# A change to a kernel

A Trainium2 kernel in raw Bass. Each change is traced through the code before it is run; then its result is given, and at the end why.

## The inputs

From the reference program:

~~~python
D_MODEL = 1024
BATCH = 1
SEQ = 256
DEPTH = 1
GRID_W = 64
CTX_LEN = 256
MIX_W = D_MODEL
F_GROUPS = 4
F_DIM = D_MODEL // 8
FOURIER_W = F_GROUPS * F_DIM
GDN_HEADS = 4
GDN_DK = D_MODEL // 8
GDN_DV = D_MODEL // 8
QK_W = GDN_HEADS * GDN_DK
V_W = GDN_HEADS * GDN_DV
IN_W = FOURIER_W + 2 * QK_W + 2 * V_W + 4 * GDN_HEADS
SHORT_CONV = 3
CHUNK = 64
D_FF = ((8 * D_MODEL // 3 + 127) // 128) * 128
EPS = 1e-6
DEPTH_2 = 2
Q_BLOCK = 128
ROPE_BASE = 10000.0
RET_HEADS = 4
RET_DK = 128
RET_DV = 256
RET_QK = RET_HEADS * RET_DK
RET_V = RET_HEADS * RET_DV
LRU_WIDTH = D_MODEL
LRU_BLOCKS = 8
LRU_BW = LRU_WIDTH // LRU_BLOCKS
CONV_W = 4
LRU_C = 8.0
FOX_HEADS = 8
FOX_DH = 128
FOX_W = FOX_HEADS * FOX_DH
D_FF_2 = 4 * D_MODEL
N_BRANCH = 3
SPLITS = (RET_QK, RET_QK, RET_V, RET_V, LRU_WIDTH, LRU_WIDTH, FOX_W, FOX_W, FOX_W, FOX_HEADS, N_BRANCH * D_MODEL)
D_IN = 2 * RET_QK + 2 * RET_V + 2 * LRU_WIDTH + 3 * FOX_W + FOX_HEADS + N_BRANCH * D_MODEL
def setup_inputs(seed=0):
    out = dict(first_inputs(seed))
    for name, value in second_inputs(seed + 1).items():
        if name != "x":
            out[name + "_2"] = value
    return out
def setup_inputs(seed=0):
    import zlib
    import numpy as np
    out = dict(_drawn_inputs(seed))
    spreads = {}
    factors = {'c_ctx': 3.913, 'conv_b_2': 3.066, 'lru_b_a_2': 38.095, 'lru_b_x_2': 8.0, 'ctx': 2.678}
    for name, (base, spread) in spreads.items():
        noise = np.random.default_rng([zlib.crc32(name.encode()), seed]).standard_normal(out[name].shape)
        drawn = base * np.exp(spread * noise) if base else spread * noise
        out[name] = jnp.asarray(drawn.astype(out[name].dtype))
    for name, factor in factors.items():
        out[name] = (out[name] * factor).astype(out[name].dtype)
    return out
~~~

## The kernel

This version passes the check below. Parts that the changes do not touch are left out, as marked.

~~~python
import math
from contextlib import ExitStack
import numpy as np
import concourse.bass as bass
from concourse import mybir
P = 128
D = 1024
KT = D // P
T = 256
TT = T // P
EPS = 1e-6
CH = 2048
# ... lines 13 to 26 left out
LAYERS = 2
# ... lines 28 to 30 left out
    at = 0
# ... lines 32 to 37 left out
    at = 0
# ... lines 39 to 44 left out
NV = VEC_FIRST + LAYERS * VEC_LAYER
C_ID, C_TRIU, C_ONES, C_OMEAN = 0, 128, 256, 384
N_COMMON = 512
# ... lines 48 to 51 left out
N_CU = max(N_CA, N_CB)
SW_AB, SW_FF, SW_WF = 0, 128, 256
N_SW = 768
def build_program(nc, io, layers=LAYERS):
    f32, f32r = mybir.dt.float32, mybir.dt.float32r
    ALU, ACT, AX = mybir.AluOpType, mybir.ActivationFunctionType, mybir.AxisListType.X
    total = N_LAYER + LAYER_CH * layers
    ADA_FIRST = 8
    ADA_N = 24 * (1 + layers) - ADA_FIRST
    ctx = ExitStack()
    with ctx:
        place = [16512]
        def room(nbytes):
            at = place[0]
            place[0] += nbytes
            assert place[0] <= 229344, place[0]
            return at
        def at(name, shape, offset, dt=f32):
            return nc.alloc_sbuf_tensor_at(name, shape, dt, offset=offset)
        def new(name, shape, dt=f32):
            n = 4
            for s in shape[1:]:
                n *= s
            return at(name, shape, room((n + 31) // 32 * 32), dt)
        raw = new("raw", [P, RAW, CH])
        w_hi = new("w_hi", [P, 2, CH], f32r)
        w_lo = new("w_lo", [P, 2, CH], f32r)
        x = new("x", [P, KT, T])
        F = [room(8192) for _ in range(4)]
        act_hi = [at(f"act_hi{i}", [P, KT, T], F[i], f32r) for i in range(2)]
        act_lo = [at(f"act_lo{i}", [P, KT, T], F[2 + i], f32r) for i in range(2)]
        R = [room(8192), room(8192)]
        ada_raw = at("ada_raw", [P, 2, CH], R[0])
        ada_acc = new("ada_acc", [P, 2, T])
        cc = new("consts_common", [P, N_COMMON])
        cu = new("consts_stage", [P, N_CU])
        vec = new("vectors", [P, NV])
        sw = new("small_weights", [P, N_SW])
        sw_hi = new("small_hi", [P, 256], f32r)
# ... lines 91 to 96 stand in the diff
        eps = new("eps", [P, 1])
        std = new("std", [P, T])
        rstd = new("rstd", [P, T])
        sm = new("smalls", [P, 12, 32])
        A = [room(8192) for _ in range(7)]
        print_left = 229344 - place[0]
        ident, triu, ones, omean = (cc[:, o:o + P] for o in (C_ID, C_TRIU, C_ONES, C_OMEAN))
        ps = ctx.enter_context(nc.psum_tensor("ps", [P, 8, 512], f32))
        sems = {}
        def S(name):
            if name not in sems:
                sems[name] = ctx.enter_context(nc.semaphore(name))
            return sems[name]
        for s in range(RAW):
            S(f"raw_loaded{s}")
        block = ctx.enter_context(nc.Block())
        class Order:
            def __init__(self, eng, name):
                self.eng, self.sem, self.n = eng, S(name), 0
            def mark(self, ins):
                ins.then_inc(self.sem, 1)
                self.n = self.n + 1
            def __call__(self, ins):
                self.mark(ins)
                self.eng.wait_ge(self.sem, self.n)
        def bc(ap, n):
            ap = ap.unsqueeze(len(ap.shape))
            return ap.to_broadcast(list(ap.shape[:-1]) + [n])
        def bmid(ap, n):
            ap = ap.unsqueeze(1)
            return ap.to_broadcast([ap.shape[0], n, ap.shape[2]])
        def flat(ap):
            s = ap.shape
            return ap if len(s) == 2 else ap.rearrange("p a b -> p (a b)") if len(s) == 3 else ap.rearrange("p a b c -> p (a b c)")
        def V(name, n=1, i=0, layer=None):
            o = V1[name] if layer is None else VEC_FIRST + layer * VEC_LAYER + VL[name]
            return vec[:, o + i:o + i + n]
        pre_kv = at("pre_kv", [P, 8, 2, T + 2], A[0])
        pre_q = at("pre_q", [P, 4, T + 2], A[0] + 16512)
        assert 16512 + 4 * 258 * 4 <= 24576
        uz = at("uz", [P, 8, T], A[3])
        y_kv = at("y_kv", [P, 8, 2, T], A[4])
        y_q = at("y_q", [P, 4, T], A[6])
        th_kv = at("th_kv", [P, 8, 2, T], A[0])
        th_q = at("th_q", [P, 4, T], A[0] + 16384)
        k_tok = at("k_tok", [P, 4, 4, P], F[0])
        v_tok = at("v_tok", [P, 4, 4, P], F[1])
        q_tok = at("q_tok", [P, 2, 4, P], F[2])
        sq_kq = at("sq_kq", [P, 16, P], A[0])
        sq_q = at("sq_q", [P, 8, P], A[1])
        kT = at("kT", [P, 4, 4, P], A[1])
        qT = at("qT", [P, 2, 4, P], F[2] + 4096)
        attnT = at("attnT", [P, 2, 2, 4, P], A[2])
        U = at("U", [P, 2, 4, 4, P], A[4])
        Bm = at("Bm", [P, 4, 4, P], A[0])
        Tm = at("Tm", [P, 4, 4, P], A[6])
        X = at("X", [P, 4, 4, P], F[3])
        dec = at("dec", [P, 2, 4, P], F[3])
        dem = at("dem", [P, 2, 4, P], F[3] + 4096)
        St = at("state", [P, 2, 4, P], A[0])
        o_tok = at("o_tok", [P, 2, 4, P], A[0] + 4096)
        Rm = at("Rm", [P, 2, 4, P], A[6])
        vn = at("vn", [P, 2, 4, P], A[6] + 4096)
        v2 = at("v2", [P, 2, 4, P], F[3])
        tmp_s = at("tmp_s", [P, 2, 4, P], F[3] + 4096)
        o_sq = at("o_sq", [P, 8, P], A[6])
        th_z = at("th_z", [P, 4, T], F[2])
        yfd = at("yfd", [P, 8, T], A[6])
        m1 = at("m1", [P, 4, 2, P], A[2])
        Z = at("Z", [P, 2, 4, 2, P], A[1])
# ... lines 167 to 173 stand in the diff
        y1 = at("y1", [P, KT, T], A[5])
        mid_hi1 = at("mid_hi1", [P, FB, T], A[0], f32r)
        mid_lo1 = at("mid_lo1", [P, FB, T], A[0] + FB * T * 4, f32r)
        ft = A[0] + 2 * FB * T * 4
        gpad = at("gpad", [P, 2, ROWS + 2, GRID_W + 2], ft)
        gacc = at("gacc", [P, 2, T], ft + 3168)
        gth = at("gth", [P, 2, T], ft + 3168 + 2048)
        gm = at("gm", [P, 2, T], ft + 3168 + 4096)
        assert ft + 3168 + 6144 <= A[6] + 8192
        y_down = at("y_down", [P, KT, T], F[0])
        sq_down = at("sq_down", [P, KT, T], F[2])
        s01 = at("s01", [P, 2 * KT, T], A[0])
        s0, s1 = s01[:, 0:KT, :], s01[:, KT:2 * KT, :]
        s2, s3, s4, s5, s6 = (at(f"s{i}", [P, KT, T], A[i]) for i in range(2, 7))
        s7, s8 = at("s7", [P, KT, T], R[0]), at("s8", [P, KT, T], R[1])
        a4, a5, a6 = s4, s5, s6
        vtok_f, vtok_r = at("vtok_f", [P, 2, D], A[2]), at("vtok_r", [P, 2, D], R[0])
        mlp_hi = at("mlp_hi", [P, 16, T], A[0], f32r)
        mlp_lo = at("mlp_lo", [P, 16, T], A[2], f32r)
        relu = at("relu", [P, 2, 512], A[6])
        rsq = at("rsq", [P, 2, 512], A[6] + 4096)
        fox_s = at("fox_s", [P, 8, 384], A[4])
        fox_pt = at("fox_pt", [P, 8, 384], A[0])
        MAT_BANK = (4, 1)
        J_OUT1, J_UP, J_DOWN = 10, 14, 36
        J_LAYER = 44
        def JL(o):
            return o if o <= L_LRU else o - 1
        LAYER_J = 92
        def loop_part(n0, count):
            k = count // 4 * 4 - (4 if n0 + count + 2 > total and count % 4 == 0 else 0)
            return k if k >= 8 else 0
        def source(e):
            return e if e < 4 else 4 + (e - 4) // 7 * 6 + ((e - 4) % 7 - ((e - 4) % 7 > 1))
        @block.sync
        def _(sp):
            sp.dma_start(vec[:, :], io["vecs"]).then_inc(S("vec_loaded"), 16)
            sp.dma_start(cc[:, :], io["consts_common"]).then_inc(S("x_loaded"), 16)
            sp.dma_start(xc[:, :, :], io["ctxT"]).then_inc(S("x_loaded"), 16)
            sp.dma_start(x[:, :, :], io["xT"]).then_inc(S("x_loaded"), 16)
            for m in range(ADA_FIRST):
                sp.dma_start(ada_first[m], io["ada"][m]).then_inc(S(f"ada_first{m}"), 16)
            def load(n, s):
                sp.dma_start(raw[:, s:s + 1, :], io["stream"][bass.ds(n, 1)].rearrange("a p n -> p a n"))\
                  .then_inc(S(f"raw_loaded{s}"), 16)
            load(0, 0)
            load(1, 1)
            sp.dma_start(sw[:, :], io["small_w"]).then_inc(S("small_loaded"), 16)
            sp.dma_start(cu[:, 0:N_CA], io["consts_a"]).then_inc(S("small_loaded"), 16)
            for s in range(2, RAW):
                load(s, s)
            rounds = total // RAW
            with sp.Fori(1, rounds) as i:
                for s in range(RAW):
                    sp.wait_ge(S("lo_ready"), i * RAW + (s - RAW + 1))
                    load(i * RAW + s, s)
            for n in range(rounds * RAW, total):
                sp.wait_ge(S("lo_ready"), n - RAW + 1)
                load(n, n % RAW)
            sp.wait_ge(S("x_new"), 2 * (2 + 2 * layers))
            sp.dma_start(io["out"], x[:, :, :]).then_inc(S("stored"), 16)
            sp.wait_ge(S("stored"), 16)
        @block.gpsimd
        def _(pool):
            order = Order(pool, "pool_order")
            def load(m, s):
                pool.dma_start(ada_raw[:, s:s + 1, :], io["ada"][bass.ds(m + ADA_FIRST, 1)].rearrange("a p n -> p a n"))\
                    .then_inc(S(f"ada_loaded{s}"), 16)
            def chunk(half, s, which, more):
                m = half * 2 + s
                order.n = m * 4
                pool.wait_ge(S(f"ada_loaded{s}"), half * 16 + 16)
                r = ada_raw[:, s, :].rearrange("p (k n) -> p k n", k=KT)
                order(nc.gpsimd.tensor_tensor(r, r, bc(cs[:, which, :], T), ALU.mult))
                order(nc.gpsimd.tensor_tensor(r[:, 0:4, :], r[:, 0:4, :], r[:, 4:8, :], ALU.add))
                order(nc.gpsimd.tensor_tensor(r[:, 0:2, :], r[:, 0:2, :], r[:, 2:4, :], ALU.add))
                if not (isinstance(half, int) and half == 0):
                    pool.wait_ge(S(f"ada_stored{s}"), half * 16)
                order(nc.gpsimd.tensor_tensor(ada_acc[:, s, :], r[:, 0, :], r[:, 1, :], ALU.add))
                pool.dma_start(io["ada_part"][bass.ds(m + ADA_FIRST, 1)].rearrange("a p n -> p a n"), ada_acc[:, s:s + 1, :])\
# ... lines 254 to 258 left out
            pool.wait_ge(S("cs_ready"), 1)
# ... lines 260 to 272 left out
            for L in range(layers):
# ... lines 274 to 276 left out
                pool.dma_start(ada_in[:, :, :], io["ada_part"][first:first + 16].rearrange("c p n -> p c n"))\
                    .then_inc(S("ada_layer"), 16)
                pool.wait_ge(S("mod_mm"), 4 + 2 * L)
                pool.dma_start(ada_in[:, 0:8, :], io["ada_part"][first + 16:first + 24].rearrange("c p n -> p c n"))\
                    .then_inc(S("ada_layer"), 16)
        @block.tensor
        def _(pe):
            mm, tr = nc.tensor.matmul, nc.tensor.transpose
            def mm3(out, ah, al, bh, bl, first, last):
                mm(out, ah, bh, start=first, stop=False)
                mm(out, ah, bl, start=False, stop=False)
                return mm(out, al, bh, start=False, stop=last)
# ... lines 289 to 315 left out
                def four(i, m):
                    for c in range(m):
                        begin(i + (n0 + c), i + (j0 + c), strict and isinstance(i, int) and i + c == 0)
                        fn((n0 + c) % 2, (j0 + c) % 2, s).then_inc(S("chunk_done"), 1)
                if count >= 8:
                    if strict:
                        four(0, 4)
                        with pe.Fori(1, count // 4) as i:
                            four(i * 4, 4)
                    else:
                        with pe.Fori(0, count // 4) as i:
                            four(i * 4, 4)
                    if count % 4:
                        four(count // 4 * 4, count % 4)
                else:
                    four(0, count)
            def deep_chunk(wp, bank, s, ready=None):
                for k in range(16):
                    if ready is not None and k >= 10 and k % 2 == 0:
                        pe.wait_ge(S("mlp_ready"), ready - 7 + k // 2)
                    last = mm3(ps[:, bank, 0:T], w_hi[:, wp, k * P:(k + 1) * P], w_lo[:, wp, k * P:(k + 1) * P],
                               mlp_hi[:, k, :], mlp_lo[:, k, :], k == 0, k == 15)
                return last
            def norm_half(k, sq, hf):
                pe.wait_ge(S("norm_sq"), 2 * k + hf + 1)
                for b in range(4 * hf, 4 * hf + 4):
                    last = mm(ps[:, 7, 0:T], omean, sq[:, b, :], start=b == 0, stop=b == KT - 1)
                if hf == 1:
                    last.then_inc(S("norm_ms"), 1)
            def norm(k, sq):
                norm_half(k, sq, 0)
                norm_half(k, sq, 1)
            def keep_warm(n, bank=6):
                for _ in range(n):
                    mm(ps[:, bank, :], ident, cc[:, :], start=True, stop=True)
            def mods(loads, src, first, count, col0, loaded="ada_in"):
                pe.wait_ge(S(loaded), 16 * loads)
                for c in range(first, first + count):
                    o = c % 2 * P
                    last = mm(ps[:, 5, col0 + c:col0 + c + 1], src[:, c // 2, o:o + P], ones[:, 0:1],
                              start=True, stop=True)
                last.then_inc(S("mod_mm"), 1)
            pe.wait_ge(S("x_loaded"), 3 * 16)
            norm(0, norm_sq1)
            pe.wait_ge(S("cs_ready"), 1)
# ... lines 361 to 372 stand in the diff
            pe.wait_ge(S("act_ready"), 4)
            job(feat_chunk, N_Q, 0, 2, 1)
            for c in range(4):
                n = N_KV + c
                begin(n, n)
                bank = n % 2 * 2
                if c == 0:
                    pe.wait_ge(S("evicted"), 2)
                feat_chunk(n % 2, bank, 0)
                feat_chunk(n % 2, bank + 1, 1).then_inc(S("chunk_done"), 1)
            pe.wait_ge(S("sw_lo"), 1)
            pe.wait_ge(S("small_loaded"), 2 * 16)
            for t in range(4):
                s, tt = t // 2, t % 2
                for k in range(KT):
                    last = mm3(ps[:, 7, t * 16:t * 16 + 16], act_hi[s][:, k, tt * P:tt * P + P],
                               act_lo[s][:, k, tt * P:tt * P + P], sw_hi[:, k * 16:k * 16 + 16],
                               sw_lo[:, k * 16:k * 16 + 16], k == 0, k == KT - 1)
            last.then_inc(S("ab_mm"), 1)
            job(feat_chunk, N_UZ, N_UZ, 4, 1, strict=True)
            pe.wait_ge(S("y_ready"), 1)
            groups = [("k", t) for t in range(4)] + [("v", t) for t in range(4)] + [("q", t) for t in range(2)]
            for g, (kind, t) in enumerate(groups):
                if g >= 3:
                    pe.wait_ge(S("tr_ev"), g - 2)
                for h in range(HEADS):
                    src = y_q[:, h, t * P:(t + 1) * P] if kind == "q" else \
                        y_kv[:, h + (4 if kind == "v" else 0), t // 2, t % 2 * P:t % 2 * P + P]
                    last = tr(ps[:, 4 + g % 3, h * P:(h + 1) * P], src, ident)
                last.then_inc(S("tr_mm"), 1)
            pe.wait_ge(S("kq_norm"), 1)
            pe.wait_ge(S("tr_ev"), 10)
            for g in range(6):
                if g >= 3:
                    pe.wait_ge(S("trb_ev"), g - 2)
                for h in range(HEADS):
                    src = k_tok[:, g, h, :] if g < 4 else q_tok[:, g - 4, h, :]
                    last = tr(ps[:, 4 + g % 3, h * P:(h + 1) * P], src, ident)
                last.then_inc(S("trb_mm"), 1)
# ... lines 412 to 414 left out
            for t in range(4):
                mm(ps[:, 7, t * 8:t * 8 + 4], triu, g_[:, t, 0:4], start=True, stop=True)
                mm(ps[:, 7, t * 8 + 4:t * 8 + 8], tril, g_[:, t, 4:8], start=True, stop=True)
                last = mm(ps[:, 7, 32 + t * 8:32 + t * 8 + 8], ones, g_[:, t, :], start=True, stop=True)
# ... lines 419 to 423 left out
            for d in range(2):
                for t in range(4):
# ... lines 426 to 429 left out
                    for h in range(HEADS):
                        mm(ps[:, bank, h * P:(h + 1) * P], kT[:, t, h, :], kT[:, t, h, :], start=True, stop=True)
                    if t >= 2:
                        for h in range(HEADS):
                            mm(ps[:, bank + 1, h * P:(h + 1) * P], kT[:, t, h, :], qT[:, t - 2, h, :], start=True, stop=True)
                    for h in range(HEADS):
                        col = d * 4 + h
                        last = mm(ps[:, bank + 2, h * P:(h + 1) * P], g_[:, t, col:col + 1].to_broadcast([P, P]),
# ... lines 438 to 442 left out
                for lvl in range(7):
# ... lines 444 to 447 left out
                    for g in range(4):
                        if lvl > 0:
                            pe.wait_ge(S("inv_u"), d * 28 + (lvl - 1) * 4 + g + 1)
                        for h in range(HEADS):
                            last = mm(ps[:, 4 + g, h * P:(h + 1) * P], Bm[:, g, h, :],
                                      ident if lvl == 0 else Tm[:, g, h, :], start=True, stop=True)
# ... lines 454 to 457 left out
                    for g in range(4):
                        pe.wait_ge(S("inv_x"), d * 24 + (lvl - 1) * 4 + g + 1)
                        for h in range(HEADS):
                            if lvl < 6:
                                mm(ps[:, 4 + g, h * 64:(h + 1) * 64], U[:, d, g, h, :], half(X[:, g, h, :], pcol),
                                   start=True, stop=True)
                            last = mm(ps[:, 4 + g, 256 + h * 64:256 + (h + 1) * 64], X[:, g, h, :],
# ... lines 465 to 468 left out
            for st in range(4):
                for d in range(2):
# ... lines 471 to 474 left out
                    for h in range(HEADS):
                        last = mm(ps[:, 4 + d, h * P:(h + 1) * P], kT[:, t, h, :], St[:, d, h, :], start=True, stop=True)
                    if t >= 2:
                        if st == 3:
                            pe.wait_ge(S("scan_o"), 2 * (d + 1))
                        for h in range(HEADS):
                            last = mm(ps[:, 6 + d, h * P:(h + 1) * P], qT[:, t - 2, h, :], St[:, d, h, :], start=True, stop=True)
                    last.then_inc(S("scan_p_mm"), 1)
                for d in range(2):
# ... lines 484 to 486 left out
                    for h in range(HEADS):
                        last = mm(ps[:, 4 + d, h * P:(h + 1) * P], U[:, d, t, h, :], Rm[:, d, h, :], start=True, stop=True)
                    last.then_inc(S("scan_w_mm"), 1)
                for d in range(2):
# ... lines 491 to 493 left out
                    for h in range(HEADS):
                        last = mm(ps[:, 4 + d, h * P:(h + 1) * P], k_tok[:, t, h, :], v2[:, d, h, :], start=True, stop=True)
                    if st >= 2:
                        pe.wait_ge(S("scan_o"), (st - 2) * 4 + d * 1 + 1)
                        for h in range(HEADS):
                            last = mm(ps[:, 6 + d, h * P:(h + 1) * P], attnT[:, d, t - 2, h, :], vn[:, d, h, :], start=True, stop=True)
# ... lines 500 to 503 left out
            for g in range(4):
                wf = sw[:, SW_WF + g * P:SW_WF + (g + 1) * P]
                o = g % 2 * T
                mm(ps[:, 4 + g // 2, o:o + P], CC, wf, start=True, stop=True)
                last = mm(ps[:, 4 + g // 2, o + P:o + T], SC, wf, start=True, stop=True)
            last.then_inc(S("four_mm"), 1)
            pe.wait_ge(S("four_ev"), 1)
            for t in range(2):
                for g in range(4):
                    last = mm(ps[:, 4 + t * 2 + g // 2, g % 2 * T:g % 2 * T + T], uz[:, g, t * P:(t + 1) * P],
# ... lines 514 to 516 left out
            for g in range(4):
                for t in range(2):
                    for m, base in enumerate((A_CL, A_SL)):
                        last = mm(ps[:, 4 + g // 2, g % 2 * T:g % 2 * T + T], Z[:, t, g, m, :],
# ... lines 521 to 523 left out
            for h in range(HEADS):
                for t in range(2):
                    last = tr(ps[:, 6 + h // 2, h % 2 * T + t * P:h % 2 * T + t * P + P], o_tok[:, t, h, :], ident)
# ... lines 527 to 569 left out
            for L in range(layers):
# ... lines 571 to 591 left out
                def cum():
                    pe.wait_ge(S("nlf_ready"), L + 1)
                    mm(ps[:, 7, 16:24], triu, nlf[:, 0, :], start=True, stop=True)
                    mm(ps[:, 7, 24:32], ones, nlf[:, 0, :], start=True, stop=False)
                    mm(ps[:, 7, 24:32], triu, nlf[:, 1, :], start=False, stop=True).then_inc(S("cum_mm"), 1)
                def fox_scores(h0):
# ... lines 598 to 600 left out
                    for h in range(h0, h0 + 4):
# ... lines 602 to 605 left out
                        mm(t0, q[:, 0:P], k[:, 0:P], start=True, stop=False)
                        mm(t0, nlf[:, 0, h:h + 1].to_broadcast([P, P]), triu, start=False, stop=True)
                        mm(t1, q[:, P:T], k, start=True, stop=False)
                        mm(t1, nlf[:, 0, h:h + 1].to_broadcast([P, P]), cc[:, C_TRIU:C_TRIU + T], start=False, stop=False)
                        mm(ps[:, bank, T:T + P], nlf[:, 1, h:h + 1].to_broadcast([P, P]), triu, start=False, stop=True)\
                            .then_inc(S("fox_s_mm"), 1)
                def fox_tr(h0):
                    if h0 == 0:
                        pe.wait_ge(S("fox_p"), L + 1)
                    for h in range(h0, h0 + 4):
# ... lines 616 to 618 left out
                        tr(ps[:, bank, 0:P], fox_s[:, h, 0:P], ident)
                        tr(ps[:, bank, P:2 * P], fox_s[:, h, P:2 * P], ident)
                        tr(ps[:, bank, 2 * P:3 * P], fox_s[:, h, 2 * P:3 * P], ident).then_inc(S("fox_t_mm"), 1)
                def fox_out():
                    pe.wait_ge(S("fox_t_ev"), L * 8 + 8)
                    for h in range(8):
                        o = h % 2 * T
                        v_ = vtok_f[:, :, h * P:(h + 1) * P]
                        mm(ps[:, 4 + h // 2, o:o + T], v_[:, 0, :], fox_pt[:, h, 0:T], start=True, stop=False)
                        last = mm(ps[:, 4 + h // 2, o + P:o + T], v_[:, 1, :], fox_pt[:, h, T:T + P], start=False, stop=True)
                    last.then_inc(S("fox_o_mm"), 1)
                def rope():
                    pe.wait_ge(S("fox_o"), L + 1)
                    for b in range(8):
                        last = mm(ps[:, 4 + b // 2, b % 2 * T:b % 2 * T + T], cu[:, B_PERM:B_PERM + P], s6[:, b, :],
                                  start=True, stop=True)
                    last.then_inc(S("rope_mm"), 1)
                def ret_scores():
                    pe.wait_ge(S("rope_done"), L + 1)
                    for h in range(HEADS):
                        for m in range(2):
                            last = mm(ps[:, 4 + h, m * T:(m + 1) * T], s6[:, 4 + h, m * P:(m + 1) * P], s6[:, h, :],
                                      start=True, stop=True)
                    last.then_inc(S("ret_s_mm"), 1)
                def ret_out():
                    pe.wait_ge(S("ret_p"), L + 1)
                    for t in range(2):
                        for h in range(HEADS):
                            out = ps[:, 4 + t * 2 + h // 2, h % 2 * T:h % 2 * T + T]
                            for m in range(t + 1):
                                last = mm(out, s1[:, h * 2 + m, t * P:(t + 1) * P], vtok_r[:, m, h * T:(h + 1) * T],
                                          start=m == 0, stop=m == t)
                    last.then_inc(S("ret_o_mm"), 1)
                def ret_tr():
# ... lines 653 to 655 left out
                    for b in range(8):
                        for t in range(2):
                            last = tr(ps[:, 4 + b // 2, b % 2 * T + t * P:b % 2 * T + t * P + P],
                                      o_[:, t, b // 2, b % 2 * P:b % 2 * P + P], ident)
# ... lines 660 to 717 left out
        def _(act):
            act_ = nc.scalar.activation
            def prep(n, s4, s2):
# ... lines 721 to 730 left out
                act_(w_hi[:, s2, :], raw[:, s4, :], ACT.Copy).then_inc(S("hi_ready"), 1)
            def evict(dst, bank, n_done, func=ACT.Copy, scale=1.0, src=None):
                act.wait_ge(S("chunk_done"), n_done + 1)
                act_(dst, ps[:, bank, :] if src is None else src, func, scale=scale).then_inc(S("evicted"), 1)
            def job(n0, j0, count, dst, func=ACT.Copy, scale=1.0, sl=slice(0, 512), hook=None):
                def four(i, m):
                    for c in range(m):
                        n = n0 + c + 2
                        if isinstance(i, int):
                            prep(i + n, (i + n) % RAW, (i + n) % 2)
                        else:
                            prep((i + n, i * (16 // RAW) + (n // RAW * 16 + 16)), n % RAW, n % 2)
                        if hook:
                            hook(i, c)
                        else:
                            evict(dst(i + c), (j0 + c) % 2, i + (n0 + c), func, scale, ps[:, (j0 + c) % 2, sl])
                looped = loop_part(n0, count)
                if looped:
                    with act.Fori(0, looped // 4) as i:
                        four(i * 4, 4)
                for r in range(looped, count, 4):
                    four(r, min(4, count - r))
            def square(src, sq, hf, sem, n):
                o = slice(4 * hf, 4 * hf + 4)
                act.wait_ge(S(sem), n)
                act_(sq[:, o, :], src[:, o, :], ACT.Square).then_inc(S("norm_sq"), 1)
            def norm(k, src, sq, first=None, second=None):
                if second is None:
                    for hf in range(2):
                        o = slice(4 * hf, 4 * hf + 4)
                        act_(sq[:, o, :], src[:, o, :], ACT.Square).then_inc(S("norm_sq"), 1)
                else:
                    if first is not None:
                        square(src, sq, 0, *first)
                    square(src, sq, 1, *second)
                act.wait_ge(S("norm_ms"), k + 1)
                act_(std[:, :], ps[:, 7, 0:T], ACT.Sqrt, bias=eps[:, :]).then_inc(S("norm_std"), 1)
            def split(e, src, hi):
                for hf in range(2):
                    act.wait_ge(S("split_src"), 2 * source(e) + hf + 1)
                    act_(hi[:, 4 * hf:4 * hf + 4, :], src[:, 4 * hf:4 * hf + 4, :], ACT.Copy).then_inc(S("split_hi"), 1)
            def load_ada(k, dst, first, count):
                last = first + count - ADA_FIRST
                for s in range(2):
                    act.wait_ge(S(f"ada_stored{s}"), (last + 1 - s) // 2 * 16)
                act.dma_start(dst[:, :, :], io["ada_part"][first:first + count].rearrange("c p n -> p c n")).then_inc(S("ada_in"), 16)
            act.wait_ge(S("vec_loaded"), 16)
            act_(cth[:, :], vec[:, 0:3 * KT], ACT.Tanh, scale=0.5).then_inc(S("c_tanh"), 1)
            act.wait_ge(S("eps_set"), 1)
# ... lines 780 to 786 stand in the diff
            prep(0, 0, 0)
            prep(1, 1, 1)
            split(1, norm_h1, act_hi[1])
            act.wait_ge(S("small_loaded"), 2 * 16)
            act_(sw_hi[:, :], sw[:, 0:256], ACT.Copy).then_inc(S("sw_hi"), 1)
            for c in range(2):
                n = N_Q + c
                prep(n + 2, (n + 2) % RAW, n % 2)
                act.wait_ge(S("chunk_done"), n + 1)
                if c == 0:
                    act.wait_ge(S("pads"), 3)
                act_(pre_q[:, 2 * c:2 * c + 2, 1:T + 1], ps[:, n % 2, :].rearrange("p (b t) -> p b t", b=2), ACT.Copy)\
                    .then_inc(S("evicted"), 1)
            for c in range(4):
                n = N_KV + c
                prep(n + 2, (n + 2) % RAW, n % 2)
                act.wait_ge(S("chunk_done"), n + 1)
                bank = n % 2 * 2
                act_(pre_kv[:, 2 * c:2 * c + 2, :, 1:T + 1],
                     ps[:, bank:bank + 2, :].rearrange("p s (b t) -> p b s t", b=2), ACT.Copy).then_inc(S("evicted"), 1)
            act.wait_ge(S("conv"), 1)
            act_(th_kv[:, :, :, :], y_kv[:, :, :, :], ACT.Tanh, scale=0.5)
            act_(th_q[:, :, :], y_q[:, :, :], ACT.Tanh, scale=0.5).then_inc(S("conv_tanh"), 1)
            job(N_UZ, N_UZ, 1, lambda i: flat(uz[:, 2 * i:2 * i + 2, :]))
            ab = sm[:, 0, :]
            act.wait_ge(S("ab_abs"), 1)
            act_(sm[:, 2, :], sm[:, 2, :], ACT.Tanh, scale=0.5)
            act_(sm[:, 3, :], sm[:, 3, :], ACT.Exp, scale=-1.0)
            act_(sm[:, 4, 0:8], V("a_log", 8), ACT.Exp).then_inc(S("ab_act"), 1)
            job(N_UZ + 1, N_UZ + 1, 3, lambda i: flat(uz[:, 2 * i + 2:2 * i + 4, :]))
            act.wait_ge(S("tr_ev"), 10)
            act_(sq_kq[:, :, :], k_tok[:, :, :, :].rearrange("p t h n -> p (t h) n"), ACT.Square)
            act_(sq_q[:, :, :], q_tok[:, :, :, :].rearrange("p t h n -> p (t h) n"), ACT.Square).then_inc(S("kq_sq"), 1)
            act.wait_ge(S("kq_ss"), 1)
            act_(sm[:, 5, 0:24], sm[:, 5, 0:24], ACT.Sqrt, scale=0.25, bias=eps[:, :]).then_inc(S("kq_std"), 1)
            for g in range(6):
                act.wait_ge(S("trb_mm"), g + 1)
                dst = kT[:, g, :, :] if g < 4 else qT[:, g - 4, :, :]
                act_(flat(dst), ps[:, 4 + g % 3, :], ACT.Copy).then_inc(S("trb_ev"), 1)
            act.wait_ge(S("gc_diff"), 1)
# ... lines 827 to 836 left out
            act_(m1[:, :, :, :].rearrange("p (a g) m n -> p a (g m n)", a=2), ps[:, 4:6, :], ACT.Copy).then_inc(S("four_ev"), 1)
            act.wait_ge(S("four_mm"), 2)
            act_(Z[:, :, :, :, :].rearrange("p t (a g) m n -> p (t a) (g m n)", a=2), ps[:, 4:8, :], ACT.Copy)\
# ... lines 840 to 842 left out
            act_(yfd[:, 0:4, :].rearrange("p (a b) t -> p a (b t)", a=2), ps[:, 4:6, :], ACT.Copy).then_inc(S("split_src"), 1)
# ... lines 844 to 851 left out
            def up_steps(i, c):
# ... lines 853 to 856 left out
                act_(gpad[:, s, 1:ROWS + 1, 1:GRID_W + 1],
                     ps[:, c % 4, T:2 * T].rearrange("p (r w) -> p r w", r=ROWS), ACT.Copy)
                act_(gacc[:, s, :], ps[:, c % 4, T:2 * T], ACT.Copy, scale=vec[:, bass.ds(e + (V1["dwc"] + 4 * FB), 1)])\
# ... lines 860 to 866 left out
            def up_silu(i, c):
# ... lines 868 to 871 left out
                act_(mid_hi1[:, bass.ds(i + (c - 1), 1), :], gm[:, s:s + 1, :], ACT.Copy).then_inc(S("mid_hi"), 1)
# ... lines 873 to 891 left out
            for L in range(layers):
                n0, j0 = N_LAYER + L * LAYER_CH, J_LAYER + L * LAYER_J
                ns, sp_ = 5 + 4 * L, 4 + 7 * L
                if L == 0:
                    act.dma_start(cu[:, 0:N_CB], io["consts_b"]).then_inc(S("consts_b"), 16)
# ... lines 897 to 922 left out
                def fox_tr(h0):
                    for h in range(h0, h0 + 4):
                        act.wait_ge(S("fox_t_mm"), L * 8 + h + 1)
                        act_(fox_pt[:, h, :], ps[:, 4 + h % 4, 0:384], ACT.Copy).then_inc(S("fox_t_ev"), 1)
                def fox_out():
                    act.wait_ge(S("fox_o_mm"), L + 1)
                    act_(s4[:, :, :].rearrange("p (a b) n -> p a (b n)", a=4), ps[:, 4:8, :], ACT.Copy).then_inc(S("fox_o"), 1)
                def fox_split():
                    act.wait_ge(S("fox_o"), L + 1)
                    for hf in range(2):
                        act_(act_hi[0][:, 4 * hf:4 * hf + 4, :], s4[:, 4 * hf:4 * hf + 4, :], ACT.Copy).then_inc(S("split_hi"), 1)
# ... lines 934 to 938 left out
                def ret_out():
                    act.wait_ge(S("ret_o_mm"), L + 1)
                    act_(s4[:, :, :].rearrange("p (a b) n -> p a (b n)", a=4), ps[:, 4:8, :], ACT.Copy).then_inc(S("ret_o"), 1)
# ... lines 942 to 1006 left out
                for hf in range(2):
                    n = n0 + L_MLP + 16 * hf
                    j = j0 + JL(L_MLP) + 16 * hf
                    def mlp_steps(i, c, n=n, j=j, hf=hf):
# ... lines 1011 to 1014 left out
                        act_(mlp_hi[:, bass.ds((i + c) * 2, 2), :], rsq[:, s, :].rearrange("p (b t) -> p b t", b=2), ACT.Copy)\
# ... lines 1016 to 1026 left out
        def _(dve):
            order = Order(dve, "dve_order")
            tt, ts, stt = nc.vector.tensor_tensor, nc.vector.tensor_scalar, nc.vector.scalar_tensor_tensor
            red = nc.vector.tensor_reduce
# ... lines 1031 to 1058 left out
            def split_lo(e, src, hi, lo):
                for hf in range(2):
                    o = slice(4 * hf, 4 * hf + 4)
                    dve.wait_ge(S("split_hi"), 2 * e + hf + 1)
                    tt(lo[:, o, :], src[:, o, :], hi[:, o, :].bitcast(f32), ALU.subtract).then_inc(S("act_ready"), 1)
            def modulate(k, e, src, dst, g, sh, hi, lo):
                marks = rs(k, src, dst)
                for b in range(KT):
                    if b % 4 == 0:
                        dve.wait_ge(S("dve_order"), marks[b // 4])
                    ins = ts(dst[:, b, :], dst[:, b, :], g[:, b:b + 1], sh[:, b:b + 1], ALU.mult, ALU.add)
                    if b % 4 == 3:
                        ins.then_inc(S("split_src"), 1)
                    else:
                        order.mark(ins)
                dve.wait_ge(S("split_src"), 2 * source(e) + 2)
                split_lo(e, dst, hi, lo)
            def residual(k, y, g):
                marks = rs(k, y, y)
                for b in range(KT):
                    if b % 4 == 0:
                        dve.wait_ge(S("dve_order"), marks[b // 4])
                    ins = stt(x[:, b, :], y[:, b, :], g[:, b:b + 1], x[:, b, :], ALU.mult, ALU.add)
                    if b % 4 == 3:
                        ins.then_inc(S("x_new"), 1)
                    else:
                        order.mark(ins)
            def softplus(dst, z, e, m, n):
                t1, t2 = sm[:, 11, 0:n], z
                order(ts(t1, e, 2.0, None, ALU.add))
                order(nc.vector.reciprocal(t1, t1))
                order(tt(t2, e, t1, ALU.mult))
                order(tt(t1, t2, t2, ALU.mult))
                order(ts(e, t1, 1.0 / 17, 1.0 / 15, ALU.mult, ALU.add))
                for odd in (13, 11, 9, 7, 5, 3, 1):
                    order(tt(e, e, t1, ALU.mult))
                    order(ts(e, e, 1.0 / odd, None, ALU.add))
                order(tt(e, e, t2, ALU.mult))
                order(stt(dst, e, 2.0, m, ALU.mult, ALU.add))
            nc.vector.memset(eps[:, :], EPS).then_inc(S("eps_set"), 1)
# ... lines 1099 to 1105 stand in the diff
            order(tt(mod_ctx[:, :], both[:, 1, :], V("b_ada", 16), ALU.add))
            tt(mod[:, 0:16], both[:, 0, :], V("b_ada", 16), ALU.add).then_inc(S("mods_done"), 1)
            dve.wait_ge(S("mods_done"), 1)
            order(stt(gs[:, 0, :], mod_ctx[:, 8:16], 1.0, V("g_pre_mix", KT), ALU.add, ALU.mult))
            order(stt(gs[:, 1, :], mod[:, 8:16], 1.0, V("g_pre_mix", KT), ALU.add, ALU.mult))
            dve.wait_ge(S("norm_sq"), 2)
            modulate(0, 0, xc, norm_h1, gs[:, 0, :], mod_ctx[:, 0:8], act_hi[0], act_lo[0])
            dve.wait_ge(S("act_ready"), 2)
            prep(0, 0, 0)
            prep(1, 1, 1)
            modulate(1, 1, x, norm_h1, gs[:, 1, :], mod[:, 0:8], act_hi[1], act_lo[1])
            dve.wait_ge(S("sw_hi"), 1)
            tt(sw_lo[:, :], sw[:, 0:256], sw_hi[:, :].bitcast(f32), ALU.subtract).then_inc(S("sw_lo"), 1)
            nc.vector.memset(pre_kv[:, :, :, 0:T + 2:T + 1], 0.0).then_inc(S("pads"), 1)
            nc.vector.memset(pre_q[:, :, 0:1], 0.0).then_inc(S("pads"), 1)
            nc.vector.memset(pre_q[:, :, T + 1:T + 2], 0.0).then_inc(S("pads"), 1)
            job(N_Q, 2)
            def conv_q():
                dve.wait_ge(S("evicted"), 2)
                for i in range(3):
                    for b in range(4):
                        w = V("conv", 1, i * 12 + b)
                        order.mark(ts(y_q[:, b, :], pre_q[:, b, 0:T], w, None, ALU.mult) if i == 0 else
                                   stt(y_q[:, b, :], pre_q[:, b, i:T + i], w, y_q[:, b, :], ALU.mult, ALU.add))
                    dve.wait_ge(S("dve_order"), order.n)
            def conv_kv(c):
                dve.wait_ge(S("evicted"), c + 3)
                for i in range(3):
                    for b in (2 * c, 2 * c + 1):
                        w = V("conv", 1, i * 12 + 4 + b)
                        y, src = y_kv[:, b, :, :], pre_kv[:, b, :, i:T + i]
                        ins = ts(y, src, w, None, ALU.mult) if i == 0 else stt(y, src, w, y, ALU.mult, ALU.add)
                        if b == 7 and i == 2:
                            ins.then_inc(S("conv"), 1)
                        else:
                            order.mark(ins)
                    dve.wait_ge(S("dve_order"), order.n)
            for c in range(4):
                job(N_KV + c, 1)
                if c == 0:
# ... lines 1146 to 1180 left out
            order(red(sm[:, 5, 0:16], sq_kq[:, :, :], AX, ALU.add))
            red(sm[:, 5, 16:24], sq_q[:, :, :], AX, ALU.add).then_inc(S("kq_ss"), 1)
# ... lines 1183 to 1219 left out
            for d in range(2):
# ... lines 1221 to 1225 left out
                for lvl in range(7):
# ... lines 1227 to 1231 left out
                    if lvl == 0:
# ... lines 1233 to 1236 left out
                        for g in range(4):
                            dve.wait_ge(S("inv_x_mm"), d * 28 + g + 1)
                            order(tt(Tm[:, g, :, :], ps[:, 4 + g, :].rearrange("p (h n) -> p h n", h=4), bmid(mask, 4), ALU.mult))
                            order.mark(tt(Tm[:, g, :, :], bmid(ident, 4), Tm[:, g, :, :], ALU.subtract))
                            tt(U[:, d, g, :, :], bmid(ident, 4), U[:, d, g, :, :], ALU.subtract).then_inc(S("inv_u"), 1)
# ... lines 1242 to 1292 left out
            red(sm[:, 5, 0:8], o_sq[:, :, :], AX, ALU.add).then_inc(S("o_ss"), 1)
# ... lines 1294 to 1333 left out
            def up_steps(i, c):
# ... lines 1335 to 1340 left out
                for at_, tap in enumerate((0, 1, 2, 3, 5, 6, 7, 8)):
                    src = gpad[:, s, tap // 3:tap // 3 + ROWS, tap % 3:tap % 3 + GRID_W]
                    w = vec[:, bass.ds(e + (V1["dwc"] + tap * FB), 1)]
# ... lines 1344 to 1381 left out
            for L in range(layers):
# ... lines 1383 to 1433 left out
                def fox_max():
                    dve.wait_ge(S("fox_s_ev"), L * 8 + 8)
                    dve.wait_ge(S("dve_order"), order.n)
                    order(red(sm[:, 7, 0:8], fox_s[:, :, 0:P], AX, ALU.max, negate=True))
                    order(red(sm[:, 7, 8:16], fox_s[:, :, P:3 * P], AX, ALU.max, negate=True))
# ... lines 1439 to 1462 left out
                def ret_mean():
                    dve.wait_ge(S("ret_o"), L + 1)
                    order(red(sm[:, 5, 0:8], s4[:, :, :], AX, ALU.add))
# ... lines 1466 to 1468 left out
                def ret_ss():
                    dve.wait_ge(S("ret_sq"), L + 1)
                    red(sm[:, 5, 0:8], s1, AX, ALU.add).then_inc(S("ret_ss"), 1)
# ... lines 1472 to 1638 left out
def _feat(w):
    k, n = w.shape
    c = w.reshape(k // P, P, n // P, P).transpose(2, 1, 0, 3)
    per = CH // (k // P * P)
    return c.reshape(-1, per, P, k // P * P).transpose(0, 2, 1, 3).reshape(-1, P, CH)
def _tok(w):
    n = w.shape[1]
    return w.reshape(KT, P, n // T, T).transpose(2, 1, 0, 3).reshape(-1, P, CH)
def _stream(a):
# ... lines 1648 to 1653 left out
    parts.append(down.transpose(0, 2, 1, 3).reshape(-1, P, CH))
    for L in range(LAYERS):
# ... lines 1656 to 1660 left out
        lru = np.concatenate([g("lru_w_a_2"), g("lru_w_x_2")]).transpose(1, 0, 2).reshape(1, P, CH)
# ... lines 1662 to 1680 left out
        at = VEC_FIRST + L * VEC_LAYER
# ... lines 1682 to 1687 left out
def arrays_of(inputs):
# ... lines 1689 to 1698 left out
    return {"xT": feat(a["x"]), "ctxT": feat(a["ctx"]), "stream": _stream(a), "ada": ada, "small_w": small,
            "vecs": _vectors(a), "consts_common": common, "consts_a": ca[:, :N_CA], "consts_b": cb[:, :N_CB]}
def kernel(**inputs):
# ... lines 1702 to 1705 left out
    io = {k: nc.dram_tensor(k, v.shape, mybir.dt.float32, kind="ExternalInput").ap() for k, v in arrays.items()}
    io["out"] = nc.dram_tensor("out", [P, KT, T], mybir.dt.float32, kind="ExternalOutput").ap()
    io["ada_part"] = nc.dram_tensor("ada_part", [24 * (1 + LAYERS), P, T], mybir.dt.float32).ap()
    build_program(nc, io)
    got = run_bass_kernel_spmd(nc, [arrays], core_ids=[0]).results[0]["out"]
    return np.ascontiguousarray(np.asarray(got).reshape(P, KT, T).transpose(2, 1, 0)).reshape(1, T, D)
~~~

## The check

Each version is built for the chip and then run in the instruction-level simulator with its race detector on. The run must end, and the outputs must be finite and agree with the reference within bounds. A version can fail by a data race, a semaphore race, a deadlock, NaN or inf, wrong values, a read of memory that it has not written, or a refusal by the build. The simulator fills memory that was never written with NaN and refuses most reads of bytes that still belong to an earlier tile. The race detector takes semaphore waits and drains, with what follows from them, as order. Queue order serves between TensorE's matmuls and transposes, except in the row-tile case below; on another engine it does not order a compute instruction's write after an earlier compute instruction's read, whatever the distance. It also counts as data races, when nothing orders them, two engines on one PSUM bank and 32-partition quadrant, reads included; two matmuls from different row tiles of one tiling mode into one bank and quadrant; and two Pool instructions in which different Q7 cores both read or both write the same 16 partitions, the cores being counted from each operand's start partition. A wait on an engine's compute instruction covers its earlier compute instructions. Most reads of SBUF or PSUM bytes last written under another tensor's name are refused, padding included.

## Change 1, to the kernel above

~~~diff
--- before.py
+++ after.py
@@ -91,6 +91,8 @@
         sw_lo = new("small_lo", [P, 256], f32r)
         cs = new("silu_c", [P, 3, KT])
         cth = new("silu_c_tanh", [P, 3 * KT])
+        cs32 = new("silu_c_wide", [P, KT, 32])
+        sel = new("strip_rows", [P, 32])
         mod = new("mod", [P, 48])
         mod_ctx = new("mod_ctx", [P, 16])
         gs = new("gain_scale", [P, 4, KT])
@@ -167,7 +169,7 @@
         norm_sq1, norm_h1 = at("norm_sq1", [P, KT, T], A[4]), at("norm_h1", [P, KT, T], A[5])
         xc = at("xc", [P, KT, T], A[3])
         ada_f, ada_a, ada_6 = at("ada_f", [P, 4, CH], F[0]), at("ada_a", [P, 3, CH], A[0]), at("ada_6", [P, 1, CH], A[6])
-        mod_rows = at("mod_rows", [2, CH], F[0])
+        mod_rows = at("mod_rows", [P, CH], F[0])
         ada_first = [ada_f[:, i, :] for i in range(4)] + [ada_a[:, i, :] for i in range(3)] + [ada_6[:, 0, :]]
         ada_in16 = at("ada_in16", [P, 16, T], A[0])
         ada_in = at("ada_in", [P, 16, T], R[0])
@@ -361,12 +363,13 @@
             for m in range(ADA_FIRST):
                 pe.wait_ge(S(f"ada_first{m}"), 16)
                 for k in range(KT):
-                    last = mm(ps[0:2, 1 + m // 2, m % 2 * T:(m % 2 + 1) * T], cs[:, 0:2, k],
-                              ada_first[m][:, k * T:(k + 1) * T], start=k == 0, stop=k == KT - 1)
+                    strip = k % 4 * 32
+                    last = mm(ps[strip:strip + 32, 1 + m // 2, m % 2 * T:(m % 2 + 1) * T], cs32[:, k, :],
+                              ada_first[m][:, k * T:(k + 1) * T], start=k < 4, stop=k >= 4)
             last.then_inc(S("mod_rows_mm"), 1)
             pe.wait_ge(S("mod_rows_ev"), 1)
             for c in range(2 * ADA_FIRST):
-                last = mm(ps[:, 5, 2 * c:2 * c + 2], mod_rows[:, c * P:(c + 1) * P], ident[0:2, 0:2], start=True, stop=True)
+                last = mm(ps[:, 5, 2 * c:2 * c + 2], mod_rows[:, c * P:(c + 1) * P], sel[:, 0:2], start=True, stop=True)
             last.then_inc(S("mod_mm"), 1)
             pe.wait_ge(S("norm_std"), 1)
             norm(1, norm_sq1)
@@ -780,7 +783,7 @@
             act.wait_ge(S("x_loaded"), 3 * 16)
             norm(0, xc, norm_sq1)
             act.wait_ge(S("mod_rows_mm"), 1)
-            act_(mod_rows[:, :].rearrange("p (a b) -> p a b", a=4), ps[0:2, 1:5, :], ACT.Copy).then_inc(S("mod_rows_ev"), 1)
+            act_(mod_rows[:, :].rearrange("p (a b) -> p a b", a=4), ps[:, 1:5, :], ACT.Copy).then_inc(S("mod_rows_ev"), 1)
             act.wait_ge(S("norm_rstd"), 1)
             norm(1, x, norm_sq1)
             split(0, norm_h1, act_hi[0])
@@ -1099,7 +1102,11 @@
             dve.wait_ge(S("c_tanh"), 1)
             c3 = cs[:, :, :].rearrange("p a k -> p (a k)")
             order(ts(cth[:, :], cth[:, :], 0.5, 0.5, ALU.mult, ALU.add))
-            tt(c3, cth[:, :], vec[:, 0:3 * KT], ALU.mult).then_inc(S("cs_ready"), 1)
+            order(tt(c3, cth[:, :], vec[:, 0:3 * KT], ALU.mult))
+            order(nc.vector.memset(cs32[:, :, :], 0.0))
+            order(nc.vector.tensor_copy(cs32[:, :, 0:3], cs[:, :, :].rearrange("p a k -> p k a")))
+            dve.wait_ge(S("x_loaded"), 16)
+            red(sel[:, :], ident.rearrange("p (s r) -> p r s", s=4), AX, ALU.add).then_inc(S("cs_ready"), 1)
             dve.wait_ge(S("cs_ready"), 1)
             dve.wait_ge(S("mod_mm"), 1)
             both = ps[:, 5, 0:32].rearrange("p (c a) -> p a c", a=2)
~~~

### Trace

1. Hunks in diff order.
 - Allocation: adds `cs32` [P, 8, 32] (1024 bytes per partition) and `sel` [P, 32] (128 bytes).
 - `mod_rows` grows from 2 to 128 partitions, still 8192 bytes per partition at F[0].
 - TensorE: each of the 64 first matmuls writes a 32-partition strip of banks 1 to 4, with `start=k < 4, stop=k >= 4`. The 16 gather matmuls into bank 5 use `sel[:, 0:2]` instead of `ident[0:2, 0:2]`.
 - ScalarE: the evacuation reads `ps[:, 1:5, :]`, all partitions.
 - VectorE: `c3` becomes an ordered op, followed by a memset, a copy, `dve.wait_ge(S("x_loaded"), 16)` and a reduce of `ident` into `sel` that now carries `cs_ready`.

2. Space. Growth is 1152 bytes. `RAW` and the names that `N_CU` and `NV` are built from sit in lines left out, so the total cannot be formed. Nothing printed shows an overflow.

3. Strips, by hand for m=0, bank 1, columns 0:256. k=0 gives partitions 0:32, k=1 gives 32:64, k=3 gives 96:128, all with start. k=4 returns to 0:32 without start and adds; k=7 returns to 96:128. For m=1, k=0 starts at columns 256:512 of the same bank and clears that quadrant's bits across the whole bank. Does that harm m=0? Its sum in that quadrant ended at k=4, and only bits are cleared, not data. The last, m=7, goes to bank 1+3=4, columns 256:512. The contraction is 128 rows for all of them, so there is one row tile and four column tiles; the Trainium skill's PSUM page lets different column tiles use one bank on disjoint partitions. Strip starts 0/32/64/96 are the legal ones. The sums hold.

4. Operand shapes. `cs32[:, k, :]` is [128, 32], so every output strip covers 32 partitions; the moving operand is [128, 256]; both are fp32. Every element of banks 1 to 4 read by ScalarE (4 strips × 4 banks × 512 columns) has been written. `last` is the m=7, k=7 matmul, and TensorE completes in order, so `mod_rows_mm` covers all 64.

5. Evacuation onto F[0]. `mod_rows` overlays `ada_f[:, 0, :]`. Could ScalarE overwrite data still in use? TensorE waits `ada_first0` to `ada_first7` and reads them before `mod_rows_mm`; ScalarE waits on that. The source [128, 4, 512] fills all 2048 columns on 128 partitions under the name `mod_rows`, so the 128-row stationary reads see only written bytes. The later `act_hi[0]` at F[0] is written by `split(0, ...)`, which waits for `split_src`; VectorE raises that after its `mod_mm` wait. TensorE's reads are therefore done.

6. Arithmetic of the gather. `sel[p, r]` is the sum over s of ident[p, 32s + r], which is 1 when p mod 32 equals r. Column 0 adds rows 0, 32, 64 and 96; column 1 adds rows 1, 33, 65 and 97. The copy puts `cs[:, a, k]` at `cs32[:, k, a]`, a=0..2, and the memset zeroes the remaining columns. Row 32j+a thus holds the part for k=j and k=j+4, and the gather adds the four parts: the previous sum in another order. Row a=2 is finite and meets a zero in `sel`. The values are right if `sel` is right.

7. VectorE chain. `order(tt(c3 ...))`, `order(memset)` and `order(tensor_copy)` each raise `dve_order` and wait on it, so the copy sees finished `cs` and lands on a finished memset. The reduce follows and raises `cs_ready` to 1; TensorE and Pool waiting on it are covered for `cs`, `cs32` and `sel`, since a wait covers that engine's earlier instructions. The visible code uses `order.n` relatively, so the extra counts move nothing visible.

8. Who writes `ident` before the reduce reads it? `ident` is `cc[:, 0:128]`, filled by `sp.dma_start(cc[:, :], io["consts_common"]).then_inc(S("x_loaded"), 16)`. The next two lines on the same queue, for `xc` and `x`, also do `.then_inc(S("x_loaded"), 16)`. Nothing on the sync queue waits between the three. The total is 48, with all three in flight.

9. Does `dve.wait_ge(S("x_loaded"), 16)` mean that `cc` has landed? The Trainium skill's DMA page says completion is not FIFO per issuing engine, that each participating engine posts its own +1, and that two DMAs in flight on one semaphore can fill each other's count. Example: 12 increments from `cc` plus 4 from `xc` make 16 while four engines' shares of `cc` are still moving. The value 16 is therefore met by different sets of increments.

10. Does an earlier VectorE wait close this? Just before stand the `eps` memset and `dve.wait_ge(S("c_tanh"), 1)`. `c_tanh` follows ScalarE's wait on `vec_loaded`, which belongs to another DMA and semaphore. ScalarE's own `act.wait_ge(S("x_loaded"), 3 * 16)` comes after the tanh and so is not carried. TensorE's wait is also 48, but VectorE takes nothing from TensorE before the reduce. No printed line closes it.

11. Comparison with the other waits: all printed ones on `x_loaded` ask 3*16, and those on `small_loaded` 2*16, the full totals, where the set of increments is unambiguous. The new 16 is the only partial threshold printed on this semaphore.

12. Deadlock: the three DMAs need nothing from VectorE, so the wait always ends. No cycle appears.

13. Weighing. Strips, gather and overlay hold. The fault is the partial wait of 16 on a semaphore fed by three unordered DMAs. It is by nature a wait that different increments can meet; the unordered read of `ident` against its DMA write is its consequence. The forecast is a semaphore race, with a data race on `cc` as the nearest alternative.

Verdict before the run: it fails with a semaphore race (chance of passing: 10 in 100).

### Result

The version failed with a semaphore race.

~~~text
SemaphoreRace: DVE (I-15409) waits for semaphore $105 x_loaded >= 16, which can be met by SP (I-146) (incremented it to 16) and also by SP (I-148) (incremented it to 48): on hardware the wait may pass after either.
~~~

## Trying a fix

Steps 8 and 9 found this fault: the message's `x_loaded >= 16` on DVE is the added `dve.wait_ge(S("x_loaded"), 16)`, and the two SP instructions are among the three loads that raise one semaphore to 48. The repair has to ask for the full 48.

~~~diff
--- before.py
+++ after.py
@@ -1106,5 +1106,5 @@
             order(nc.vector.memset(cs32[:, :, :], 0.0))
             order(nc.vector.tensor_copy(cs32[:, :, 0:3], cs[:, :, :].rearrange("p a k -> p k a")))
-            dve.wait_ge(S("x_loaded"), 16)
+            dve.wait_ge(S("x_loaded"), 3 * 16)
             red(sel[:, :], ident.rearrange("p (s r) -> p r s", s=4), AX, ALU.add).then_inc(S("cs_ready"), 1)
             dve.wait_ge(S("cs_ready"), 1)
~~~

At 48 all increments of the three loads are needed, so `ident` has landed before the reduce reads it, as at the waits of TensorE and ScalarE. The loads need nothing from VectorE, so no cycle arises, and no space is added. What remains is a second fault that the first one hid: the strips, an accumulation across them, or the overlay on F[0] in lines left out. Chance of passing: 77 in 100.

The patched version passed the check.

The run confirms that at the full total no other increment can meet the wait; the patched version was not run on a chip. The patch cures the fault and keeps the whole change. "The repair has to ask for the full 48" is too strong: a semaphore for the `consts_common` load alone would also serve. The price is that the reduce, and Pool behind `cs_ready`, now also wait for `xc` and `x`, which `sel` does not need.

## Why change 1 failed

On a semaphore that several DMAs increment, a wait below the total is safe only if each increment it does not count is ordered after the wait, or after the increments it does count; three loads in flight give neither order. At the full total no increment is left uncounted. That the loads give neither order rests on the message and on the completion order in the Trainium skill's DMA page. Before the change VectorE read no `ident` here, and its next step waited for `mod_mm`, behind TensorE's own full wait.

On a chip. By the skill page's account a chip could be harmed too: part of `cc` could still be stale when `sel` is formed, giving wrong modulation values out of the gather. A chip run of this kernel: not run.

The trace in hindsight. The forecast of the trace was right. Steps 8 and 9 decided it, and step 10 shut the one way out, since `c_tanh` descends only from `vec_loaded`.

Step 2 left the space total open because of left-out lines. The patched version keeps the same allocations, so its pass settles the build's space check. It also keeps the strips, the gather and the `mod_rows` overlay, so its pass covers them for the checker, not for a chip. The second fault that the try's forecast allowed for did not appear.

To carry over. For a wait on a semaphore that several DMAs increment, check whether the threshold is their full total, or else whether each increment it does not count is ordered after the wait or after the increments it counts. Without either, a partial threshold does not show that the first-issued DMA has landed.
